# A change to a kernel

A Trainium2 kernel in raw Bass. Each change is traced through the code before it is run; then its result is given, and at the end why.

## The inputs

From the reference program:

~~~python
D_MODEL = 1024
BATCH = 1
SEQ = 256
DEPTH = 1
CTX_LEN = 256
GRID_W = 64
EPS = 1e-6
NEG_INF = -1e30
GDN_HEADS = 4
GDN_DK = 128
GDN_DV = 128
GDN_QKV = GDN_HEADS * (2 * GDN_DK + GDN_DV)
GDN_WIDTH = GDN_HEADS * GDN_DV
SHORT_CONV = 5
CHUNK = 64
ATT_HEADS = 8
ATT_KV_HEADS = 2
ATT_GROUP = ATT_HEADS // ATT_KV_HEADS
ATT_HD = 64
ATT_WIDTH = ATT_HEADS * ATT_HD
ATT_KV_WIDTH = ATT_KV_HEADS * ATT_HD
WINDOW = 128
ATT_BLOCK = 128
ROPE_BASE = 10000.0
AXIS_DIM = ATT_HD // 2
STATE_SIZES = (GDN_QKV, 2 * GDN_HEADS, 2 * GDN_HEADS, ATT_KV_WIDTH, ATT_KV_WIDTH)
REST_SIZES = (GDN_WIDTH, ATT_WIDTH, ATT_WIDTH, D_MODEL, D_MODEL)
N_STATE = GDN_QKV + 4 * GDN_HEADS + 2 * ATT_KV_WIDTH
N_IN = N_STATE + GDN_WIDTH + 2 * ATT_WIDTH + 2 * D_MODEL
DEPTH_2 = 2
HEAD_DIM = 64
SB_HEADS = 4
DIL_HEADS = 4
HGRN_HEADS = 4
HGRN_DK = 128
HGRN_DV = 128
SB_WIDTH = SB_HEADS * HEAD_DIM
DIL_WIDTH = DIL_HEADS * HEAD_DIM
HGRN_WIDTH = HGRN_HEADS * HGRN_DV
D_FF = 2816
QBLK = 128
def setup_inputs(seed=0):
    out = dict(first_inputs(seed))
    for name, value in second_inputs(seed + 1).items():
        if name != "x":
            out[name + "_2"] = value
    return out
def setup_inputs(seed=0):
    import zlib
    import numpy as np
    out = dict(_drawn_inputs(seed))
    spreads = {}
    factors = {'ctx': 3.569,
     'c_ctx': 2.724,
     'norm_w': 8.0,
     'b_mod': 8.0,
     'a_log': 3.439,
     'gdn_norm_w': 30.193,
     'q_norm_w': 8.0,
     'k_norm_w': 8.0,
     'sink': 8.0,
     'q_norm_g_2': 200.0,
     'k_norm_g_2': 200.0,
     'hgrn_norm_g_2': 200.0,
     'hgrn_lb_logits_2': 27.327,
     'b_mod_2': 4.63,
     'ffn1_w_gate_2': 4.77,
     'ffn1_w_up_2': 4.473,
     'ffn1_w_down_2': 4.448,
     'ffn2_w_gate_2': 5.649,
     'ffn2_w_up_2': 5.085,
     'ffn2_w_down_2': 5.113}
    for name, (base, spread) in spreads.items():
        noise = np.random.default_rng([zlib.crc32(name.encode()), seed]).standard_normal(out[name].shape)
        drawn = base * np.exp(spread * noise) if base else spread * noise
        out[name] = jnp.asarray(drawn.astype(out[name].dtype))
    for name, factor in factors.items():
        out[name] = (out[name] * factor).astype(out[name].dtype)
    return out
~~~

## The kernel

This version passes the check below. Parts that the changes do not touch are left out, as marked.

~~~python
import concourse.bass as bass
from concourse import mybir
from contextlib import ExitStack
import numpy as np
T, D, P = 256, 1024, 128
FF = 2816
NEG = -1e30
CONST_PARTS = [("ident", 128), ("U", 7 * 128), ("Uinc", 128), ("Linc", 128), ("ones", 128),
               ("stadd", 128), ("stmul", 128), ("stlow", 128), ("win", 512), ("dcnt", 512), ("dadd", 512),
               ("r1c", 128), ("r1s", 128), ("r2c", 128), ("r2s", 128)]
def const_table():
    i = np.arange(128)
# ... lines 13 to 46 left out
ALU, ACT, AX = mybir.AluOpType, mybir.ActivationFunctionType, mybir.AxisListType
# ... lines 48 to 58 left out
class Lane:
    def __init__(self, e, sem, steps):
        self.e, self.sem, self.steps, self.n, self.known = e, sem, steps, 0, {}
    def wait_ge(self, *keys):
        want = {}
        for key in keys:
            for sem, n in self.steps.of(key):
                want[id(sem)] = (sem, max(n, want.get(id(sem), (sem, 0))[1]))
        for sem, n in want.values():
            if self.known.get(id(sem), 0) < n:
                self.known[id(sem)] = n
                self.e.wait_ge(sem, n)
    def done(self, ins, *keys):
        self.n += 1
        ins.then_inc(self.sem, 1)
        for key in keys:
            self.steps.note(key, self.sem, self.n)
    def op(self, ins, *keys):
        self.done(ins, *keys)
        self.known[id(self.sem)] = self.n
        self.e.wait_ge(self.sem, self.n)
    def fence(self, name):
        self.steps.note(("fence", name), self.sem, self.n)
        self.wait_ge(("fence", name))
def run(*threads):
    live = list(threads)
    while live:
        for t in list(live):
            if next(t, live) is live:
                live.remove(t)
def tick(t, n=1):
    for _ in range(n):
        next(t, None)
# ... lines 92 to 105 left out
def over(a, b):
    return a.unsqueeze(1).broadcast_to([128, b, a.shape[-1]])
# ... lines 108 to 114 left out
class Store:
    def __init__(self, nc, ctx, I, steps):
        self.nc, self.ctx, self.I, self.steps = nc, ctx, I, steps
# ... lines 118 to 124 left out
        self.C, at = {}, 0
# ... lines 126 to 130 left out
        self.bc = self.sb("bc", [128, 800])
        self.misc = self.sb("misc", [128, 680])
        self.X = self.sb("X", [128, 2, 1024])
        self.gates = self.sb("gates", [128, 4, 1024])
# ... lines 135 to 148 left out
    def sb(self, name, shape):
        return self.ctx.enter_context(self.nc.sbuf_tensor(name, shape, f32))
    def sbr(self, name, shape):
        return self.ctx.enter_context(self.nc.sbuf_tensor(name, shape, f32r))
    def sem(self, name):
        return self.ctx.enter_context(self.nc.semaphore(name))
# ... lines 155 to 183 left out
    def place(self):
        I, small, take = self.I, self.small, self.take
        self.half, self.epsc, self.onec = small(16), small(1), small(1)
# ... lines 187 to 189 left out
        rows, head = self.rows, CONST_PARTS[0][1]
# ... lines 191 to 211 left out
        self.w_gdn, self.w_qn, self.w_kn = bcast(I["gdn_norm_w"][0], 128), bcast(I["q_norm_w"][0], 64), bcast(I["k_norm_w"][0], 64)
# ... lines 213 to 225 left out
        self.KB, self.VB = take(4, 128), take(4, 128)
        mark = self.at
        self.QT, self.KT, self.KTOK, self.VTOK = take(4, 256), take(4, 512), take(4, 4, 128), take(4, 4, 128)
        after = self.at
# ... lines 230 to 234 left out
        self.S = take(2, 512)
        self.ZA, self.QB, self.ZB = take(2, 512), take(2, 512), take(2, 512)
# ... lines 237 to 252 left out
        self.QR, self.TMP, self.KBT = take(2, 4, 128), take(512), take(512)
# ... lines 254 to 266 left out
        self.ssb, self.rsb = small(16), small(16)
# ... lines 268 to 286 left out
class Tensor(Lane):
    def __init__(self, e, sem, M):
        super().__init__(e, sem, M.steps)
        self.M, self.held, self.turn, self.sums = M, {}, {}, "mods"
# ... lines 291 to 298 left out
        self.M.banks[key] = b
# ... lines 300 to 302 left out
    def tr(self, o, in_):
        return self.e.transpose(o, in_, self.M.C["ident"])
# ... lines 305 to 312 left out
        self.M, self.slots = M, 0
    def fetch(self, key, src, a, b):
        M, n = self.M, self.slots
        self.slots += 1
        M.slots[key] = (n, a, b)
# ... lines 318 to 329 left out
class Chunk:
    def __init__(self, n, w, c0, k, out, bias, plus=0.0, gate=None):
        self.n, self.w, self.c0, self.k, self.out, self.bias, self.plus, self.gate = n, w, c0, k, out, bias, plus, gate
def chunks(M):
    wm, n = M.I["w_mod"][0], 0
    M.mods = {}
    M.gbias = {}
    def gate(w, c0, k, gi, src, after):
        nonlocal n
        out = []
        for hf in range(2):
            out.append(Chunk(n, w, c0 + hf * 512, k, M.gates[:, gi, hf * 512:hf * 512 + 512], None,
                             gate=(gi, src, after, ("gbias", gi, n - hf), hf)))
            n += 1
# ... lines 344 to 350 stand in the diff
        for l, part in parts:
            w, bcl = M.I["w_mod_2"][l], M.cols[:, 1 + l, 0:72]
            if part % 3 == 2:
                gi = (1 + 3 * l + part // 3) % 4
                out += gate(w, part * 1024, 2, gi, M.I["b_mod_2"][l, part * 1024:(part + 1) * 1024], ends[part] if l else free.get(part))
                continue
# ... lines 357 to 361 left out
    done = [M.mods["first"]] + [M.mods[s] for s in ((0, 0), (0, 2), (1, 0)) if s < (l, sub)]
    return done[-1][-1].n
def sp_mods(sp, cs):
    M = sp.M
    for c in cs:
        if c.gate and c.gate[4] == 0:
            gi, src, after, key, _ = c.gate
            if after is not None:
                sp.wait_ge(after)
            sp.e.dma_start(M.gates[:, gi, :], src.partition_broadcast(128)).then_inc(M.s_gate[gi], 16)
# ... lines 372 to 379 left out
def pe_mod_sums(pe, c, pool):
    M, a = pe.M, pe.M.accs[:, c.n % 2, :]
    b = pe.bank(("modps", c.n), pool)
    pe.wait_ge(("mod sum", c.n))
    if c.gate:
        ins = pe.mm(b, M.C["ones"], a)
    else:
        for j in range(4):
            ins = pe.mm(b[:, j:j + 1], a[:, j * 128:(j + 1) * 128], M.C["ones"][:, 0:1])
    pe.done(ins, ("modps", c.n))
def pe_mods(pe, cs):
    before = None
# ... lines 392 to 396 left out
        before = c
# ... lines 398 to 400 left out
    M, a = v.M, v.M.accs[:, c.n % 2, :]
    key, w = ("mod", c.n, kt // 4), M.cvec[c.k][:, kt:kt + 1]
    src = M.slot(key)[:, kt % 4, :]
# ... lines 404 to 410 left out
def v_mod_end(v, c):
    M, key = v.M, ("modps", c.n)
# ... lines 413 to 415 left out
        v.done(v.e.tensor_tensor(c.out, M.ps(key), c.out, ALU.add), ("free", key))
    else:
        v.done(v.e.scalar_tensor_tensor(c.out, M.ps(key)[:, 0:4], c.plus, c.bias, ALU.add, ALU.add), ("free", key))
def v_mods(v, cs):
    before = None
# ... lines 421 to 426 left out
        before = c
# ... lines 428 to 430 left out
    M = a.M
    for dst, src in M.loads[name]:
# ... lines 433 to 435 left out
    M = a.M
# ... lines 437 to 444 left out
    for name, src, dst, ss in (("x", M.X, M.XN, M.ssx), ("ctx", M.CTXT, M.CN, M.ssc)):
        for b in range(2):
            a.done(a.e.activation(dst[:, b, :], src[:, b, :], ACT.Square, accum_out=ss[:, b:b + 1]), ("ss", name))
    for name, src, dst, rs in (("x", M.X, M.XN, M.rsx), ("ctx", M.CTXT, M.CN, M.rsc)):
# ... lines 449 to 454 left out
    M = v.M
# ... lines 456 to 465 left out
def pool_setup(g):
    M = g.M
    g.wait_ge(("half",))
# ... lines 469 to 472 left out
    M = pe.M
# ... lines 474 to 480 left out
    M = pe.M
# ... lines 482 to 506 left out
    M = v.M
# ... lines 508 to 514 left out
        v.done(v.e.tensor_tensor(M.mc1[:, k, :], col, M.cols[:, 1, 72:88], ALU.add), ("free", ("ccol",)), ("mc1 raw", k))
# ... lines 516 to 519 left out
    M = pe.M
# ... lines 521 to 527 left out
def act_h(a):
    M = a.M
    a.wait_ge(("mc1",))
    for k in range(8):
        a.wait_ge(("h", k))
        a.done(a.e.activation(M.H[:, k, 0:256], M.ps(("h", k))[:, 0:256], ACT.Identity, bias=M.mc1[:, 1, k:k + 1],
                            scale=M.mc1[:, 1, 8 + k:9 + k]), ("h ctx", k), ("free", ("h", k)))
def v_h(v):
    M = v.M
# ... lines 537 to 555 left out
def squares(M, name, j):
# ... lines 557 to 560 left out
    M, w_ = pe.M, WIDTH[name]
# ... lines 562 to 566 left out
def pe_tokens(pe, i, src, *after):
    for blk in range(4):
        b = pe.bank(("tok", i, blk), "low")
        pe.wait_ge(*after)
        for h in range(4):
            ins = pe.tr(b[:, HS[h]], src[:, h, blk * 128:(blk + 1) * 128])
        pe.done(ins, ("tok", i, blk))
def pe_state(pe, mods):
    M, H = pe.M, pe.M.H
    pe.sums = "mod3"
    for blk in range(4):
# ... lines 578 to 583 left out
    for i, (name, ch, j) in enumerate(SERIAL):
        key, w_ = ("wq", name, j // 2), WIDTH[name]
# ... lines 586 to 590 left out
        if i == 0:
            b = pe.bank(("gsum",), "low")
            pe.wait_ge(("gg",), ("in", "tab"))
            for m, masks in enumerate((("Uinc", "Linc"), ("stlow", "stmul"), ("ones", "ones"))):
                for d, mask in enumerate(masks):
                    ins = pe.mm(b[:, m * 32 + d * 16:m * 32 + d * 16 + 16], M.C[mask], M.GG[:, :, d * 4:d * 4 + 4])
# ... lines 597 to 606 left out
        tick(mods, 2)
# ... lines 608 to 610 left out
    M = a.M
# ... lines 612 to 617 left out
    M = a.M
# ... lines 619 to 622 left out
def act_rms(a, name, rs):
    for j in range(4):
        a.wait_ge(("sq", name, j if name == "k" else j | 1))
        a.done(a.e.activation(rs[:, j, :], squares(a.M, name, j), ACT.Ln, bias=a.M.epsc), ("ln", name),
               ("free", ("sqb", name, j * WIDTH[name] // 512)))
    a.wait_ge(("ln", name))
    a.done(a.e.activation(flat(rs), flat(rs), ACT.Exp, scale=-0.5), ("rs", name))
def act_tokens(a, i, dst):
    for blk in range(4):
        key = ("tok", i, blk)
        a.wait_ge(key)
        a.done(a.e.activation(dst[:, blk, :, :].rearrange("p h d -> p (h d)"), a.M.ps(key), ACT.Copy), ("free", key), ("tok out", i))
def act_state(a):
    M = a.M
# ... lines 637 to 639 left out
    a.op(a.e.activation(M.tA, M.GG, ACT.Abs))
    a.op(a.e.activation(M.tA, M.tA, ACT.Exp, scale=-1.0))
# ... lines 642 to 647 stand in the diff
    for m, o in enumerate((M.EGC, M.EDEC, M.EGL)):
        for d in range(2):
# ... lines 650 to 662 left out
    M = a.M
# ... lines 664 to 667 left out
    M = v.M
# ... lines 669 to 680 left out
def v_normed(v, name, dst, rs, scale):
    v.wait_ge(("rs", name))
    for j in range(4):
        v.done(v.e.scalar_tensor_tensor(dst[:, j, :], dst[:, j, :], scale, rs[:, j, :], ALU.mult, ALU.mult), ("normed", name))
def v_state(v, mods):
    M = v.M
    for blk in range(4):
# ... lines 688 to 691 left out
        v.done(v.e.tensor_copy(M.KB[:, blk, :], ps[:, 16:144]), ("kvb",))
        v.done(v.e.tensor_copy(M.VB[:, blk, :], ps[:, 144:272]), ("free", key), ("kvb",))
    v.wait_ge(("gb", 3), ("in", "bc"))
    v.op(v.e.tensor_tensor(M.GG, M.GB[:, :, 8:16], over(M.w_dtb, 4), ALU.add), ("graw",))
# ... lines 696 to 698 left out
    v.done(v.e.scalar_tensor_tensor(M.GG, M.GG, -1.0, over(M.ea, 4), ALU.mult, ALU.mult), ("gg",))
    v.wait_ge(("beta",))
    v.done(v.e.tensor_scalar(M.NBETA, M.BETA, -1.0, None, ALU.mult), ("nbeta",))
    for i in range(12):
# ... lines 703 to 710 left out
        tick(mods, 2)
def pool_state(g):
# ... lines 713 to 718 stand in the diff
            g.wait_ge(("silu", i0 + j), ("sq", name, j - 2), ("sq", "k", 3 - (j + 1) % 2) if name == "q" else ("sq", name, j - 2))
            g.done(g.e.tensor_tensor(M.SQ[j % 2][:, 0:w_], src[:, j, :], src[:, j, :], ALU.mult), ("square", name, j))
# ... lines 721 to 723 left out
def pool_masks(g, n0, n1):
    M = g.M
    g.wait_ge(("gg",), ("in", "tab"))
    for n in range(n0, n1):
        s, blk, d, turned = DECAYS[n]
        mask = M.C["stmul"] if turned else M.C["stlow"] if d == 0 else M.C["Linc"]
        g.wait_ge(("dec", n - 4))
        g.done(g.e.tensor_tensor(heads(M.ET[n % 4]), overh(mask), overt(M.GG[:, 2 * s + blk, d * 4:d * 4 + 4]), ALU.mult), ("et", n))
def pool_delta(g):
    M = g.M
# ... lines 734 to 738 left out
    g.wait_ge(("tok", 1, 3), ("normed", "k"), ("normed", "q"))
# ... lines 740 to 744 left out
    for n, mask in ((4, "Uinc"), (6, "Uinc"), (8, "Linc"), (9, "Linc")):
        g.wait_ge(("kqm raw", n))
# ... lines 747 to 764 stand in the diff
    return [(d, 2 * s + (c if d == 0 else 1 - c), (c if d == 0 else 1 - c)) for d in range(2)]
def sp_tok(sp, key, w, c0):
# ... lines 767 to 770 left out
    M = pe.M
    bs = [pe.bank((key, blk), pool) for blk in range(2)]
    for kt in range(8):
        src = (key, "w", kt // 4)
        pe.wait_ge(src)
        for blk in range(2):
# ... lines 777 to 784 left out
def sp_rest(sp, part):
    for n in part:
        yield from sp_tok(sp, ("rest", n), sp.M.I["w_in"][0], 1808 + n * 512)
def pe_rest(pe, part):
    for n in part:
        yield from pe_tok(pe, ("rest", n), 256, "mods" if n == 0 else "rest")
def act_rest(a, n, *after):
    M = a.M
    name, o0, fn = REST[n]
    dst = {"ZA": M.ZA, "QB": M.QB, "ZB": M.ZB, "GA": M.GA, "GBm": M.GBm}[name]
    a.wait_ge((("rest", n),), *after)
    for blk in range(2):
        key = (("rest", n), blk)
        a.done(a.e.activation(dst[:, blk, o0:o0 + 512], M.ps(key), fn), ("rest out", n), ("free", key))
def sp_delta(sp, mods):
# ... lines 800 to 805 stand in the diff
        ins = pe.mm(b[col:col + width, at * width:(at + 1) * width], lhsT, rhs)
    pe.done(ins, key)
def pe_decay(pe, n):
    M = pe.M
    s, blk, d, turned = DECAYS[n]
# ... lines 811 to 820 left out
    rhs = M.C["Linc"] if turned else M.C["Uinc"] if d == 0 else M.C["stmul"]
# ... lines 822 to 824 left out
def pe_delta(pe, mods):
    M = pe.M
# ... lines 827 to 829 left out
    for blk in range(2):
# ... lines 831 to 835 left out
    for n in range(4, 10):
        pe_decay(pe, n)
        if n in (5, 7):
            tick(fill, 1)
    tick(fill, 12)
# ... lines 841 to 851 left out
    tick(fill, 1)
    tick(mods, 4)
# ... lines 854 to 867 left out
    tick(fill, 1)
    tick(mods, 8)
# ... lines 870 to 882 left out
    for n, (s, c) in enumerate(STEPS):
        first, ends = n == 0, n == 3
        for d, blk, ch in orders(s, c) if not first else ():
# ... lines 886 to 890 left out
        tick(fill, 1)
        for d, blk, ch in orders(s, c):
            b = pe.bank(("vn", n, d), "chain")
            pe.wait_ge(("rhs", n, d), ("x6 out", s), ("vb1",), ("tok out", 1))
            for h in range(4):
                if first:
                    rhs = M.VTOK[:, blk, h, :] if d == 0 else M.VB1[:, blk, h, :]
                else:
# ... lines 899 to 904 stand in the diff
                ins = pe.mm(b[:, HS[h]], M.QT[:, h, ch * 128:(ch + 1) * 128], M.S[:, d, HS[h]])
            pe.done(ins, ("qs", n, d))
        tick(fill, 1)
        for d, blk, ch in orders(s, c):
            if not ends:
# ... lines 910 to 914 left out
        tick(fill, 1)
        for d, blk, ch in orders(s, c) if s == 1 else ():
# ... lines 917 to 921 left out
    run(fill)
def act_delta(a):
    M = a.M
# ... lines 925 to 930 stand in the diff
        a.done(a.e.activation(blocks(M.F, b, 0, b), turned(M.TX, b, 0), ACT.Copy), ("blocks",))
    for s in range(2):
# ... lines 933 to 960 left out
def v_substitute(v):
    M = v.M
# ... lines 963 to 966 left out
    for k in range(31, 0, -1):
        w_ = 32 - k
        if w_ < 3:
            t = M.TS[:, 0:k * w_].rearrange("p (c r) -> p c r", r=k)
            v.op(v.e.tensor_tensor(t, M.AT[:, k, 0:k].unsqueeze(1).broadcast_to([128, w_, k]),
                                   M.XS[:, k, k:32].unsqueeze(2).broadcast_to([128, w_, k]), ALU.mult))
            x = M.XS[:, 0:k, k:32].rearrange("p r c -> p c r")
        else:
            t = M.TS[:, 0:k * w_].rearrange("p (r c) -> p r c", c=w_)
            v.op(v.e.tensor_tensor(t, M.AT[:, k, 0:k].unsqueeze(2).broadcast_to([128, k, w_]),
                                   M.XS[:, k, k:32].unsqueeze(1).broadcast_to([128, k, w_]), ALU.mult))
# ... lines 978 to 986 left out
def v_triangles(v, n0, n1):
    M = v.M
    v.wait_ge(("nbeta",), ("in", "tab"))
    for n in range(n0, n1):
        s, blk, d, turn = DECAYS[n]
# ... lines 992 to 997 left out
        if turn:
            continue
        v.wait_ge(("dd", n), ("kk", blk4))
        for h in range(4):
# ... lines 1002 to 1008 stand in the diff
    v_substitute(v)
    for s in range(2):
        key = ("y5", s, 1)
        tick(mods, 4 - 2 * s)
# ... lines 1013 to 1015 left out
    for s in range(2):
        key, m0, m1 = ("x5", s, 1), slice(s * 16, s * 16 + 8), slice(s * 16 + 8, s * 16 + 16)
        tick(mods, 4 - 4 * s)
# ... lines 1019 to 1022 left out
        v.done(v.e.tensor_copy(M.F[96:128, m1, 64:96], ps[96:128, 8:16, :]), ("x5 out", s, 1), ("free", key))
    for s in range(2):
        key = ("y6", s, 1)
        tick(mods, 3 - 2 * s)
# ... lines 1027 to 1029 left out
    for s in range(2):
        key = ("x6", s, 1)
        tick(mods, 2 - 2 * s)
# ... lines 1033 to 1035 left out
    for n, (s, c) in enumerate(STEPS):
        first, ends = n == 0, n == 3
        for d, blk, ch in orders(s, c) if not first else ():
            key = ("ks", n, d)
            v.wait_ge(key, ("negb",), ("vb1",), ("tok out", 1), ("vn", n - 1, d))
            src = M.VTOK if d == 0 else M.VB1
# ... lines 1042 to 1048 stand in the diff
            if d == 0:
                v.done(v.e.tensor_tensor(heads(M.VN[:, d, :]), heads(M.ps(key)), overt(M.BETA[:, blk, 0:4]), ALU.mult),
                       ("vnew", n, d), ("free", key))
            else:
                v.done(v.e.tensor_copy(M.VN[:, d, :], M.ps(key)), ("vnew", n, d), ("free", key))
        for d, blk, ch in orders(s, c) if s == 1 else ():
# ... lines 1055 to 1058 left out
            for h in range(4):
                eg = M.EGC[:, blk, d * 4 + h:d * 4 + h + 1]
                if c == 0:
                    ins = v.e.tensor_scalar(M.O[:, ch, HS[h]], M.ps(key)[:, HS[h]], eg, None, ALU.mult)
# ... lines 1063 to 1069 stand in the diff
                v.wait_ge(key)
                if first:
                    v.done(v.e.tensor_copy(M.S[:, d, :], M.ps(key)), ("state", n, d), ("free", key))
# ... lines 1073 to 1076 left out
                                                        M.ps(key)[:, HS[h]], ALU.mult, ALU.add), ("state", n, d), ("free", key))
        for d, blk, ch in orders(s, c) if s == 1 else ():
# ... lines 1079 to 1087 stand in the diff
    M = v.M
    t3 = tmp[:, 0:nh * hd].rearrange("p (h d) -> p h d", d=hd)
    for b in range(nb):
        x3 = xv[:, b, :].rearrange("p (h d) -> p h d", d=hd)
        v.op(v.e.tensor_tensor(t3, x3, x3, ALU.mult))
        v.op(v.e.tensor_reduce(M.ssb[:, b * nh:(b + 1) * nh], t3, AX.X, ALU.add))
    v.op(v.e.tensor_scalar(M.ssb[:, 0:nb * nh], M.ssb[:, 0:nb * nh], 1.0 / hd, 1e-6, ALU.mult, ALU.add), ("hms", name))
def pool_rstd(g, name, n):
    M = g.M
    g.wait_ge(("hms", name))
    g.done(g.e.tensor_tensor(M.rsb[:, 0:n], M.ssb[:, 0:n], M.half[:, 0:n], ALU.pow), ("hrs", name))
def v_head_norm(v, name, xv, nb, nh, hd, wv, tmp, *keys):
    M = v.M
    v_squares(v, name, xv, nb, nh, hd, tmp)
    v.wait_ge(("hrs", name))
    for b in range(nb):
# ... lines 1104 to 1119 stand in the diff
    M = pe.M
    pe.wait_ge(("roped",))
    for t4 in range(4):
        b = pe.bank(("qbt", t4), "att")
        for blk in range(2):
            ins = pe.tr(b[:, blk * 128:(blk + 1) * 128], M.QR[:, blk, t4, :])
        pe.done(ins, ("qbt", t4))
    b = pe.bank(("kbt",), "att")
    for j, blk in enumerate(ORDER):
        ins = pe.tr(b[:, j * 128:(j + 1) * 128], M.KB[:, blk, :])
    pe.done(ins, ("kbt",))
    yield
    def scores(u):
        blk, kv = UNITS[u]
        base = 64 * kv
        pe.wait_ge(("turned",))
        for t4 in range(4):
            b = pe.bank(("sc", u, t4), "att")
            pe.done(pe.mm(b, M.QBT[base:base + 64, t4, blk * 128:(blk + 1) * 128], M.KBT[base:base + 64, :]), ("sc", u, t4))
            if t4 % 2:
                yield
        yield
    def values(u):
        blk, kv = UNITS[u]
        base = 64 * kv
        for t4 in range(4):
            b = pe.bank(("pt", u, t4), "att")
            pe.wait_ge(("soft", u))
            for j in range(4):
                ins = pe.tr(b[:, j * 128:(j + 1) * 128], M.SM[u % 2][:, t4, j * 128:(j + 1) * 128])
            pe.done(ins, ("pt", u, t4))
            if t4 % 2:
                yield
        bo = pe.bank(("bo", u), "bo")
        for t4 in range(4):
            pe.wait_ge(("pt out", u, t4))
            for j in range(4):
                ins = pe.mm(bo[:, t4 * 64:t4 * 64 + 64], M.PT[t4][:, j * 128:(j + 1) * 128], M.VB[:, ORDER[j], base:base + 64],
                            j == 0, j == 3)
            pe.done(ins, ("pv", u, t4))
            if t4 % 2:
# ... lines 1161 to 1166 left out
def act_attention(a):
    M = a.M
    for t4 in range(4):
        a.wait_ge(("qbt", t4))
        a.done(a.e.activation(M.QBT[:, t4, :], M.ps(("qbt", t4))[:, 0:256], ACT.Copy), ("free", ("qbt", t4)))
# ... lines 1172 to 1174 left out
    def scores(u):
        sm, (mx, nm, den, es) = M.SM[u % 2], M.smalls[u % 2]
        a.wait_ge(("ob", u - 2))
        for t4 in range(4):
            a.wait_ge(("sc", u, t4))
            a.done(a.e.activation(sm[:, t4, 256:512], M.ps(("sc", u, t4))[:, 256:512], ACT.Copy, scale=0.125), ("sm ctx", u, t4))
            if t4 % 2:
# ... lines 1182 to 1184 left out
        for t4 in range(4):
            a.done(a.e.activation(sm[:, t4, :], sm[:, t4, :], ACT.Exp, bias=nm[:, t4:t4 + 1], accum_out=den[:, t4:t4 + 1]), ("soft", u))
        yield
    def values(u):
        for t4 in (1, 3):
            a.wait_ge(("pt", u, t4), ("pv", u - 1, t4))
            a.done(a.e.activation(M.PT[t4], M.ps(("pt", u, t4)), ACT.Copy), ("pt out", u, t4), ("free", ("pt", u, t4)))
# ... lines 1192 to 1194 left out
    yield from scores(0)
    for u in range(4):
# ... lines 1197 to 1233 stand in the diff
    def scores(u):
        blk, kv = UNITS[u]
        sm, (mx, nm, den, es) = M.SM[u % 2], M.smalls[u % 2]
        v.wait_ge(("ob", u - 2))
        for t4 in range(4):
            v.wait_ge(("sm ctx", u, t4))
            v.op(v.e.scalar_tensor_tensor(sm[:, t4, 0:256], M.ps(("sc", u, t4))[:, 0:256], 0.125, M.C["win"][:, blk * 256:(blk + 1) * 256],
                                          ALU.mult, ALU.add), ("free", ("sc", u, t4)))
            if t4 % 2:
                yield
        sk = M.w_sink[:, kv * 4:kv * 4 + 4]
        v.op(v.e.tensor_reduce(mx, sm, AX.X, ALU.max))
# ... lines 1246 to 1252 left out
    def values(u):
        blk, kv = UNITS[u]
        den = M.smalls[u % 2][2]
        for t4 in (0, 2):
            v.wait_ge(("pt", u, t4), ("pv", u - 1, t4))
            v.done(v.e.tensor_copy(M.PT[t4], M.ps(("pt", u, t4))), ("pt out", u, t4), ("free", ("pt", u, t4)))
# ... lines 1259 to 1261 left out
        v.done(v.e.tensor_tensor(M.OB[:, blk, kv * 256:kv * 256 + 256].rearrange("p (h d) -> p h d", d=64),
                                 M.ps(("bo", u))[:, 0:256].rearrange("p (h d) -> p h d", d=64),
                                 den.unsqueeze(2).broadcast_to([128, 4, 64]), ALU.mult), ("ob", u), ("free", ("bo", u)))
# ... lines 1265 to 1270 left out
def pe_turn(pe, name, src, nb, nk, pool="all", *after):
    M = pe.M
    for k in range(nk):
        b = pe.bank(("turn", name, k), pool)
        pe.wait_ge(*after)
        for j in range(nb):
# ... lines 1277 to 1279 left out
def act_turn(a, name, dst, nb, nk, *keys):
    M = a.M
    for k in range(nk):
        key = ("turn", name, k)
        a.wait_ge(key)
        a.done(a.e.activation(dst[:, k, :], M.ps(key)[:, 0:nb * 128], ACT.Copy), ("free", key), *keys)
# ... lines 1286 to 1290 left out
    M = pe.M
    bs = [[pe.bank(("o", name, blk, hf), "outx") for hf in range(2)] for blk in range(2)]
    for blk, kt in [(b_, k_) for k_ in range(nk - 4) for b_ in range(2)] + [(b_, k_) for b_ in range(2) for k_ in range(nk - 4, nk)]:
# ... lines 1294 to 1307 left out
    I = sp.M.I
# ... lines 1309 to 1312 left out
    M = pe.M
    yield from pe_rest(pe, [5, 6])
    yield from pe_turn(pe, "ya", M.O, 2, 4, "rest", ("ya gated",))
    for blk in range(2):
# ... lines 1317 to 1326 left out
    M = a.M
# ... lines 1328 to 1333 left out
def v_beside(v):
    M = v.M
# ... lines 1336 to 1338 left out
    v.wait_ge(("rest out", 0))
# ... lines 1340 to 1342 left out
    for blk in range(2):
        for hf in range(2):
            c, key = slice(hf * 512, hf * 512 + 512), ("o", "a", blk, hf)
            v.wait_ge(key, ("rest out", 3), ("rest out", 4))
            v.done(v.e.tensor_tensor(M.GA[:, blk, c], M.GA[:, blk, c], M.ps(key), ALU.mult), ("free", key), ("ga",))
            yield
def v_merge(v):
    M = v.M
    v.wait_ge(("rest out", 2), ("ob", 0), ("ob", 1), ("ob", 2), ("ob", 3))
    v.done(v.e.tensor_tensor(M.OB, M.OB, M.ZB, ALU.mult), ("yb gated",))
    for blk in range(2):
        v.wait_ge(("o", "b", blk), ("rest out", 5), ("rest out", 6))
        for hf in range(2):
            c, key = slice(hf * 512, hf * 512 + 512), ("o", "b", blk, hf)
            v.done(v.e.tensor_tensor(M.GBm[:, blk, c], M.GBm[:, blk, c], M.ps(key), ALU.mult), ("free", key), ("gb mul", blk))
# ... lines 1358 to 1360 left out
    M = pe.M
# ... lines 1362 to 1368 left out
    M = a.M
# ... lines 1370 to 1372 left out
    M = a.M
# ... lines 1374 to 1380 left out
    M = v.M
# ... lines 1382 to 1392 left out
    for l, src in ((0, e4), (1, p4)):
# ... lines 1394 to 1411 left out
    M = v.M
# ... lines 1413 to 1447 left out
def act_join(a, l, sub):
    M = a.M
    for blk in range(2):
        for hf in range(2):
            a.wait_ge(("x", l, sub, blk, hf), ("modps", chunks_before(M, l, sub)), ("ss", l, sub, blk - 1))
            a.done(a.e.activation(M.accs[:, hf, :], M.X[:, blk, hf * 512:hf * 512 + 512], ACT.Square,
                                  accum_out=M.ss4[:, 2 * blk + hf:2 * blk + hf + 1]), ("ss", l, sub, blk))
def pool_join(g, l, sub):
    M = g.M
    for blk in range(2):
# ... lines 1458 to 1460 left out
    M = pe.M
    for blk in range(2):
        for half in range(2):
# ... lines 1464 to 1469 left out
    M, m, key = v.M, v.M.mc2[l], ("modin", l, sub, blk, 0)
# ... lines 1471 to 1475 left out
def act_modulated(a, l, sub, blk):
    M, m, key = a.M, a.M.mc2[l], ("modin", l, sub, blk, 1)
    cs, cc = 24 * sub, 24 * sub + 8
    a.wait_ge(key)
    for k in range(4, 8):
        a.done(a.e.activation(M.H[:, k, blk * 128:(blk + 1) * 128], M.ps(key)[:, HS[k % 4]], ACT.Identity, bias=m[:, cs + k:cs + k + 1],
                              scale=m[:, cc + k:cc + k + 1]), ("free", key), ("h", l, sub, blk, 1))
# ... lines 1483 to 1499 left out
    I, name = sp.M.I, "ffn1" if sub == 0 else "ffn2"
# ... lines 1501 to 1551 left out
def act_ffn(a, l, sub):
    M = a.M
# ... lines 1554 to 1559 left out
    def high(blk, half):
        k, t = slice(4 * half, 4 * half + 4), slice(blk * 128, blk * 128 + 128)
        a.wait_ge(("h", l, sub, blk, half))
# ... lines 1563 to 1588 left out
    M = g.M
# ... lines 1590 to 1593 left out
def v_ffn(v, l, sub, work):
    M = v.M
    SG = spare(M)
    def emit(p):
        n, key, r0, rn, wd_, ends = p
# ... lines 1599 to 1602 left out
    def low(blk, half):
        k, t = slice(4 * half, 4 * half + 4), slice(blk * 128, blk * 128 + 128)
        v.wait_ge(("hhi", l, sub, blk, half))
# ... lines 1606 to 1628 left out
    M = pe.M
# ... lines 1630 to 1656 left out
        for blk in range(2):
# ... lines 1658 to 1702 left out
    M = pe.M
# ... lines 1704 to 1715 left out
def act_projections(a, l):
    M = a.M
# ... lines 1718 to 1723 left out
                a.done(a.e.activation(dst[:, j, :], M.ps(key)[:, 0:256], ACT.Copy), ("free", key), ("out", l, flag))
            yield
    for _, name in TOKS:
# ... lines 1727 to 1729 left out
        a.wait_ge((("tok", l, name),), *([("heads", l, "q" if name == "va" else "k")] if name in ("va", "vd") else []))
# ... lines 1731 to 1733 left out
def v_projections(v, l):
    M = v.M
# ... lines 1736 to 1740 left out
                v.done(v.e.tensor_copy(M.QH[:, j, :], M.ps(key)[:, 0:256]), ("free", key), ("out", l, "qh"))
            yield
    for _, name in TOKS:
        for _ in range(3):
            yield
        if name in ("va", "vd"):
            dst, c0, c1 = (M.QD, 256, 512) if name == "va" else (M.KD2, 0, 256)
            v.wait_ge((("tok", l, name),))
# ... lines 1749 to 1754 left out
def second(M, lv):
    hw = 1 << lv
# ... lines 1757 to 1762 left out
    M = pe.M
# ... lines 1764 to 1766 left out
    for blk in range(2):
# ... lines 1768 to 1789 left out
    for blk in range(2):
# ... lines 1791 to 1798 left out
def act_recurrence(a, l):
    M = a.M
# ... lines 1801 to 1803 left out
    a.done(a.e.activation(D0, D0, ACT.Ln, bias=M.onec), ("rln", l, 0))
# ... lines 1805 to 1807 left out
    a.done(a.e.activation(D1, D1, ACT.Ln, bias=M.onec), ("rln", l, 1))
# ... lines 1809 to 1816 left out
    for lv in range(8):
        hw = 1 << lv
        D, G = M.DX[lv % 2], M.GC
# ... lines 1820 to 1835 left out
    for blk in range(2):
        a.wait_ge(("ro", l, blk), ("sca", l, 6))
        for h in range(4):
            a.done(a.e.activation(M.M1[blk][:, HS[h]], M.ps(("ro", l, blk))[:, HS[h]], ACT.Square,
                                  accum_out=M.ssb[:, blk * 4 + h:blk * 4 + h + 1]), ("squares", l))
    yield
def v_recurrence(v, l):
    M = v.M
# ... lines 1844 to 1866 left out
    def decayed(lv):
        hw = 1 << lv
        D = M.DX[lv % 2]
# ... lines 1870 to 1875 left out
    def masked(lv):
        hw = 1 << lv
# ... lines 1878 to 1883 left out
    for blk in range(2):
# ... lines 1885 to 1896 left out
    v.wait_ge(("squares", l))
    v.op(v.e.tensor_scalar(M.ssb[:, 0:8], M.ssb[:, 0:8], 1.0 / 128, 1e-6, ALU.mult, ALU.add), ("hms", ("y", l)))
    yield
    v.wait_ge(("hrs", ("y", l)))
    for blk in range(2):
# ... lines 1902 to 1906 left out
def pool_level(g, l, lv):
    M = g.M
    hw, D, G = 1 << lv, M.DX[lv % 2], M.GC
# ... lines 1910 to 1917 left out
    else:
        d4, g4 = chunks64(D), chunks64(G)
        ends = lambda c: g4[:, :, c, 63:64].broadcast_to([128, 4, 64])
# ... lines 1921 to 1925 left out
    M = g.M
# ... lines 1927 to 1944 left out
    M = pe.M
# ... lines 1946 to 1975 left out
def pe_turned(pe, l, kp, *after):
    M = pe.M
    b = pe.bank(("turn", l, kp), "sd")
    pe.wait_ge(*after)
    for k in range(2):
        for blk in range(2):
# ... lines 1982 to 1985 left out
    M, key = a.M, ("turn", l, kp)
    a.wait_ge(key, ("lq", l, 7), ("diag", l, 1))
    a.done(a.e.activation(M.YT[:, 2 * kp:2 * kp + 2, :], M.ps(key).rearrange("p (k t) -> p k t", k=2), ACT.Copy), ("free", key), ("yt", l, kp))
def act_stick(a, l):
    M = a.M
# ... lines 1991 to 1993 left out
        a.done(a.e.activation(M.Z[:, h, :], M.ps(key)[:, 0:384], ACT.Copy, scale=0.125), ("free", key), ("z out", l))
    a.wait_ge(("z out", l))
    a.op(a.e.activation(M.EE, M.Z, ACT.Abs))
    a.op(a.e.activation(M.EE, M.EE, ACT.Exp, scale=-1.0))
    a.done(a.e.activation(M.EE, M.EE, ACT.Ln, bias=M.onec), ("ln1", l))
# ... lines 1999 to 2007 left out
    M = v.M
# ... lines 2009 to 2020 left out
        v.done(v.e.tensor_tensor(M.Z[:, h, :], M.Z[:, h, :], M.ps(key)[:, 0:384], ALU.subtract), ("free", key), ("less tail", l))
# ... lines 2022 to 2032 left out
    M = pe.M
    for name, src in (("q", M.QD), ("k", M.KD2)):
# ... lines 2035 to 2043 left out
    for qb in range(2):
# ... lines 2045 to 2055 left out
    M = pe.M
    for qb, hs in ((0, (0, 1, 2, 3)), (1, (0, 1)), (1, (2, 3))):
# ... lines 2058 to 2065 left out
    M = pe.M
    b = pe.bank(("dbo", l), "dbo")
    for qb in range(2):
# ... lines 2069 to 2075 left out
    M = a.M
# ... lines 2077 to 2081 left out
        a.done(a.e.activation(dst, M.ps(key).rearrange("p (k t) -> p k t", k=2), ACT.Copy), ("free", key), ("dturned", l, name))
# ... lines 2083 to 2085 left out
    for qb in range(2):
# ... lines 2087 to 2091 left out
    M = a.M
    for qb, hs in ((0, (0, 1, 2, 3)), (1, (0, 1)), (1, (2, 3))):
# ... lines 2094 to 2097 left out
def v_dilated(v, l):
    M = v.M
# ... lines 2100 to 2102 left out
    for name, x, w in (("q", M.QD, M.w_qg[l]), ("k", M.KD2, M.w_kg[l])):
        x3 = x.rearrange("p b (h d) -> p (b h) d", d=64)
        x4 = x.rearrange("p b (h d) -> p b h d", d=64)
        x5 = x.rearrange("p b (h s f) -> p b h s f", h=4, s=2)
        t3 = M.TM.rearrange("p (n d) -> p n d", d=64)
# ... lines 2108 to 2112 left out
        v.wait_ge(("hrs", (name, l)))
# ... lines 2114 to 2119 left out
        v.wait_ge(("rope half", l, name))
# ... lines 2121 to 2125 left out
    for qb in range(2):
# ... lines 2127 to 2134 left out
        v.done(v.e.tensor_tensor(sm, sm, mx.unsqueeze(2).broadcast_to([128, 4, nk]), ALU.subtract), ("dless", l, qb))
    yield
    yield
    for qb in range(2):
        sm, den, nk = M.SM2[qb], M.smalls[qb][2], 128 * (qb + 1)
        v.wait_ge(("dexp", l, qb))
        v.op(v.e.tensor_tensor(sm, sm, over(M.C["dcnt"][:, qb * 256:qb * 256 + nk], 4), ALU.mult), ("dprob", l, qb))
        v.op(v.e.tensor_reduce(den, sm, AX.X, ALU.add))
# ... lines 2143 to 2172 left out
def v_mixer(v, l):
# ... lines 2174 to 2180 left out
    for qb in range(2):
        v.done(v.e.tensor_tensor(M.Y[:, qb, 256:512].rearrange("p (h d) -> p h d", d=64),
                                 M.ps(("dbo", l))[:, qb * 256:qb * 256 + 256].rearrange("p (h d) -> p h d", d=64),
                                 M.smalls[qb][2].unsqueeze(2).broadcast_to([128, 4, 64]), ALU.mult), ("free", ("dbo", l)), ("yd", l))
SUBS = [(l, sub) for l in range(2) for sub in range(3)]
def sync_program(sp):
# ... lines 2187 to 2198 left out
    sp.e.dma_start(M.O_DRAM.rearrange("o (b p) d -> p (o b) d", p=128), M.X[:, :, :]).then_inc(M.s_out, 16)
    sp.e.wait_ge(M.s_out, 16)
def tensor_program(pe):
# ... lines 2202 to 2205 left out
    pe.fence("h")
    mods = pe_mods(pe, M.mods["first"])
    pe_state(pe, mods)
# ... lines 2209 to 2215 stand in the diff
    for l, sub in SUBS:
        pe_turn_in(pe, l, sub)
# ... lines 2218 to 2221 left out
def vector_program(v):
# ... lines 2223 to 2226 left out
    v.fence("h")
# ... lines 2228 to 2231 left out
    v.fence("delta")
    run(v_attention(v), slow(v_beside(v), 2), mods)
# ... lines 2234 to 2241 left out
def scalar_program(a):
# ... lines 2243 to 2245 left out
    a.fence("h")
# ... lines 2247 to 2249 left out
    a.fence("delta")
    run(act_attention(a), slow(act_beside(a), 2))
# ... lines 2252 to 2258 left out
def pool_program(g):
    pool_setup(g)
    g.fence("h")
    pool_state(g)
    pool_delta(g)
    g.fence("delta")
# ... lines 2265 to 2324 left out
~~~

## The check

Each version is built for the chip and then run in the instruction-level simulator with its race detector on. The run must end, and the outputs must be finite and agree with the reference within bounds. A version can fail by a data race, a semaphore race, a deadlock, NaN or inf, wrong values, a read of memory that it has not written, or a refusal by the build. The simulator fills memory that was never written with NaN and refuses most reads of bytes that still belong to an earlier tile.

## Change 1, to the kernel above

~~~diff
--- before.py
+++ after.py
@@ -344,7 +344,7 @@
         return out
     M.mods["first"] = gate(wm, 2048, 0, 0, M.I["b_mod"][0, 2048:3072], None)
     ends = {2: ("residual", "first"), 5: ("residual", 0, 0), 8: ("residual", 0, 1)}
-    free = {5: ("fence", "delta"), 8: ("fence", "delta")}
+    free = {2: ("fence", "delta"), 5: ("fence", "delta"), 8: ("fence", "delta")}
     for key, parts in (("first", [(0, p) for p in range(3)]), ((0, 0), [(0, p) for p in range(3, 8)]),
                        ((0, 2), [(0, 8)] + [(1, p) for p in range(3)]), ((1, 0), [(1, p) for p in range(3, 8)]), ((1, 2), [(1, 8)])):
         out = M.mods.setdefault(key, [])
@@ -642,6 +642,7 @@
     a.done(a.e.activation(M.tB, M.tA, ACT.Ln, bias=M.onec), ("soft",))
     a.wait_ge(("in", "bc"))
     a.done(a.e.activation(M.ea, M.w_alog, ACT.Exp), ("ea",))
+    act_head_squares(a, "kb", M.KB, 4, 2, ("kvb",))
     act_padded(a, 0)
     a.wait_ge(("gsum",))
     bv = M.ps(("gsum",))[:, 0:96].rearrange("p (m d b h) -> p m d b h", m=3, d=2, h=4)
@@ -713,6 +714,8 @@
     M = g.M
     for c in M.CB:
         g.done(g.e.memset(c, 0.0), ("cb clear",))
+    g.wait_ge(("in", "tab"), ("in", "bc"))
+    run(pool_heads(g, "kb", M.KB, 4, 2, M.w_kn, (2, 3)))
     for name, i0, src in (("k", 0, M.KT), ("q", 8, M.QT)):
         for j in range(4):
             w_ = WIDTH[name]
@@ -747,18 +750,20 @@
         for k in range(2):
             t = M.KQM[:, KQ[n], k, :].rearrange("p (h t) -> p h t", h=2)
             g.done(g.e.tensor_tensor(t, t, over(M.C[mask], 2), ALU.mult), ("kqm",))
-    g.wait_ge(("tok out", 1))
+    g.wait_ge(("tok out", 1), ("head squares", "qb"))
     for blk in range(4):
         g.done(g.e.tensor_tensor(M.VB1[:, blk, :, :], M.VTOK[:, blk, :, :], overt(M.BETA[:, blk, 4:8]), ALU.mult), ("vb1",))
     g.wait_ge(("negc",))
     g.done(g.e.tensor_tensor(M.NEGC[:, :, 4:8], M.NEGC[:, :, 4:8], M.BETA[:, :, 4:8], ALU.mult), ("negb",))
+    queries = pool_heads(g, "qb", M.QB, 2, 8, M.w_qn, (0, 1), M.QR)
+    tick(queries)
     for n, (s, c) in enumerate(STEPS[:3]):
         for d, blk, ch in orders(s, c):
             g.wait_ge(("x6 out", 1), ("kd", n - 1, d), ("tok out", 0))
             g.done(g.e.tensor_tensor(heads(M.KD[:, d, :]), M.KTOK[:, blk, :, :], overt(M.EDEC[:, blk, d * 4:d * 4 + 4]), ALU.mult),
                    ("kdec", n, d))
-        if n < 2:
-            pool_rstd(g, ("kb", "qb")[n], 8 + 8 * n)
+        if n == 0:
+            run(queries)
 KQ = {4: 0, 6: 2, 8: 1, 9: 3}
 STEPS = [(s, c) for s in range(2) for c in range(2)]
 def orders(s, c):
@@ -800,6 +805,7 @@
     run(sp_rest(sp, [1, 2, 0, 3]))
     tick(mods, 16)
     run(sp_rest(sp, [4]))
+    tick(mods, 8)
 def pe_blocks(pe, key, col, pairs, width):
     b = pe.bank(key, "chain")
     for at, lhsT, rhs in pairs:
@@ -899,6 +905,7 @@
                     rhs = M.RHS[:, d, HS[h]]
                 ins = pe.mm(b[:, HS[h]], F[:, first_m(s, ch, d) + h, :], rhs)
             pe.done(ins, ("vn", n, d))
+        tick(mods, 3)
         for d, blk, ch in orders(s, c) if s == 1 else ():
             b = pe.bank(("qs", n, d), "chain")
             for h in range(4):
@@ -925,6 +932,7 @@
     act_tokens(a, 1, M.VTOK)
     act_decays(a, 4, 10)
     act_rest(a, 1, ("dd read", 9), ("dd read", 7))
+    act_head_squares(a, "qb", M.QB, 2, 8, ("rest out", 1), ("hrs", "kb"))
     act_rest(a, 2)
     a.wait_ge(("tx",), ("clear",))
     for b in range(4):
@@ -1002,7 +1010,7 @@
             v.done(v.e.scalar_tensor_tensor(M.B[:, m0 + h, :], M.ps(("kk", blk4))[:, HS[h]], M.NBETA[:, blk4, d * 4 + h:d * 4 + h + 1],
                                             M.DD[n % 4][:, HS[h]], ALU.mult, ALU.mult), ("b",), ("dd read", n), ("free", ("kk", blk4)))
 def v_delta(v, mods):
-    M, prep = v.M, v_prepare(v)
+    M = v.M
     v_normed(v, "q", M.QT, M.RSQ, 128 ** -0.5)
     v_triangles(v, 4, 10)
     v.wait_ge(("b",), ("dd read", 9))
@@ -1042,7 +1050,7 @@
             for h in range(4):
                 v.done(v.e.scalar_tensor_tensor(M.RHS[:, d, HS[h]], M.ps(key)[:, HS[h]], M.NEGC[:, blk, d * 4 + h:d * 4 + h + 1],
                                                 src[:, blk, h, :], ALU.mult, ALU.add), ("rhs", n, d), ("free", key))
-        tick(prep, 1)
+        tick(mods, 1)
         for d, blk, ch in orders(s, c):
             key = ("vn", n, d)
             v.wait_ge(key, ("kd", n - 1, d), ("ov", n - 1, d))
@@ -1063,7 +1071,7 @@
                 else:
                     ins = v.e.scalar_tensor_tensor(M.O[:, ch, HS[h]], M.ps(key)[:, HS[h]], eg, M.O[:, ch, HS[h]], ALU.mult, ALU.add)
                 v.done(ins, ("free", key), ("o raw", n, d))
-        tick(prep, 2)
+        tick(mods, 1)
         for d, blk, ch in orders(s, c):
             key = ("kd", n, d)
             if not ends:
@@ -1079,9 +1087,6 @@
             key = ("ov", n, d)
             v.wait_ge(key, ("o raw", n, d))
             v.done(v.e.tensor_tensor(M.O[:, ch, :], M.O[:, ch, :], M.ps(key), ALU.add), ("free", key), ("o", n, d))
-        if not ends:
-            tick(prep, 1)
-    run(prep)
 ORDER = [2, 3, 0, 1]
 UNITS = [(blk, kv) for blk in range(2) for kv in range(2)]
 def v_squares(v, name, xv, nb, nh, hd, tmp):
@@ -1104,16 +1109,42 @@
         x3 = xv[:, b, :].rearrange("p (h d) -> p h d", d=hd)
         v.op(v.e.tensor_tensor(x3, x3, M.rsb[:, b * nh:(b + 1) * nh].unsqueeze(2).broadcast_to([128, nh, hd]), ALU.mult))
         v.op(v.e.tensor_tensor(x3, x3, over(wv, nh), ALU.mult), *keys)
-def v_rope(v, src, nh, c_, s_, ax, tmp):
-    hw = 32 // ax
-    x4 = src.rearrange("p (h a f) -> p h a f", h=nh, a=2 * ax)
-    t4 = tmp[:, 0:nh * 64].rearrange("p (h a f) -> p h a f", h=nh, a=2 * ax)
-    s3 = s_.rearrange("p (a f) -> p a f", a=2 * ax)
-    for i in range(2 * ax):
-        v.op(v.e.tensor_tensor(t4[:, :, i, :], x4[:, :, i ^ 1, :], s3[:, i, :].unsqueeze(1).broadcast_to([128, nh, hw]), ALU.mult))
-    x3 = src.rearrange("p (h d) -> p h d", d=64)
-    v.op(v.e.tensor_tensor(x3, x3, over(c_, nh), ALU.mult))
-    return x3, tmp[:, 0:nh * 64].rearrange("p (h d) -> p h d", d=64)
+def act_head_squares(a, name, xv, nb, nh, *after):
+    M, n = a.M, 0
+    a.wait_ge(*after)
+    for b in range(nb):
+        for h in range(nh):
+            a.done(a.e.activation(M.gates[:, 3, n * 64:n * 64 + 64], xv[:, b, h * 64:h * 64 + 64], ACT.Square,
+                                  accum_out=M.ssb[:, n:n + 1]), ("head squares", name))
+            n += 1
+    a.wait_ge(("head squares", name))
+    a.done(a.e.activation(M.ssb[:, 0:n], M.ssb[:, 0:n], ACT.Identity, bias=M.epsc, scale=1.0 / 64), ("hms", name))
+def pool_heads(g, name, xv, nb, nh, wv, roped, out=None):
+    M = g.M
+    g.wait_ge(("hms", name))
+    g.op(g.e.tensor_tensor(M.rsb[:, 0:nb * nh], M.ssb[:, 0:nb * nh], M.half[:, 0:nb * nh], ALU.pow), ("hrs", name))
+    for b in range(nb):
+        x3 = xv[:, b, :].rearrange("p (h d) -> p h d", d=64)
+        g.op(g.e.tensor_tensor(x3, x3, M.rsb[:, b * nh:(b + 1) * nh].unsqueeze(2).broadcast_to([128, nh, 64]), ALU.mult))
+        g.op(g.e.tensor_tensor(x3, x3, over(wv, nh), ALU.mult))
+    tmp = M.gates[:, 1, :].rearrange("p (b n) -> p b n", b=2)[:, :, 0:nh * 64]
+    for blk in range(2):
+        c_, s_ = M.C["r1c"][:, blk * 64:blk * 64 + 64], M.C["r1s"][:, blk * 64:blk * 64 + 64].rearrange("p (a f) -> p a f", a=4)
+        x, t4 = xv[:, roped[blk], :], tmp[:, blk, :].rearrange("p (h a f) -> p h a f", h=nh, a=4)
+        x4, x3 = x.rearrange("p (h a f) -> p h a f", h=nh, a=4), x.rearrange("p (h d) -> p h d", d=64)
+        for i in range(4):
+            g.op(g.e.tensor_tensor(t4[:, :, i, :], x4[:, :, i ^ 1, :], s_[:, i, :].unsqueeze(1).broadcast_to([128, nh, 16]), ALU.mult))
+        g.op(g.e.tensor_tensor(x3, x3, over(c_, nh), ALU.mult))
+    yield
+    for blk in range(2):
+        x3, t3 = (t.rearrange("p (h d) -> p h d", d=64) for t in (xv[:, roped[blk], :], tmp[:, blk, :]))
+        if out is None:
+            g.op(g.e.tensor_tensor(x3, x3, t3, ALU.add), ("roped",))
+            continue
+        for kv in range(2):
+            g.done(g.e.tensor_tensor(out[:, blk, :, kv * 64:kv * 64 + 64], x3[:, kv * 4:kv * 4 + 4, :], t3[:, kv * 4:kv * 4 + 4, :], ALU.add),
+                   ("roped",))
+    yield
 def pool_attention(g):
     pool_rstd(g, "o", 8)
 def pe_attention(pe):
@@ -1197,37 +1228,6 @@
         if u < 3:
             yield from scores(u + 1)
         yield from values(u)
-def v_prepare(v):
-    M = v.M
-    wq, wk = M.w_qn, M.w_kn
-    for name, xv, nb, nh, wv in (("kb", M.KB, 4, 2, wk), ("qb", M.QB, 2, 8, wq)):
-        if name == "qb":
-            v.wait_ge(("rest out", 1))
-        t3 = M.TMP[:, 0:nh * 64].rearrange("p (h d) -> p h d", d=64)
-        for b in range(nb):
-            x3 = xv[:, b, :].rearrange("p (h d) -> p h d", d=64)
-            v.op(v.e.tensor_tensor(t3, x3, x3, ALU.mult))
-            v.op(v.e.tensor_reduce(M.ssb[:, b * nh:(b + 1) * nh], t3, AX.X, ALU.add))
-            if nh == 8 or b % 2:
-                yield
-        v.op(v.e.tensor_scalar(M.ssb[:, 0:nb * nh], M.ssb[:, 0:nb * nh], 1.0 / 64, 1e-6, ALU.mult, ALU.add), ("hms", name))
-        yield
-        v.wait_ge(("hrs", name))
-        for b in range(nb):
-            x3 = xv[:, b, :].rearrange("p (h d) -> p h d", d=64)
-            v.op(v.e.tensor_tensor(x3, x3, M.rsb[:, b * nh:(b + 1) * nh].unsqueeze(2).broadcast_to([128, nh, 64]), ALU.mult))
-            v.op(v.e.tensor_tensor(x3, x3, over(wv, nh), ALU.mult))
-            if nh == 8 or b % 2:
-                yield
-    for blk in range(2):
-        c_, s_ = M.C["r1c"][:, blk * 64:blk * 64 + 64], M.C["r1s"][:, blk * 64:blk * 64 + 64]
-        x3, t3 = v_rope(v, M.QB[:, blk, :], 8, c_, s_, 2, M.TMP)
-        for kv in range(2):
-            v.op(v.e.tensor_tensor(M.QR[:, blk, :, kv * 64:kv * 64 + 64], x3[:, kv * 4:kv * 4 + 4, :], t3[:, kv * 4:kv * 4 + 4, :], ALU.add))
-        yield
-        x3, t3 = v_rope(v, M.KB[:, 2 + blk, :], 2, c_, s_, 2, M.TMP)
-        v.op(v.e.tensor_tensor(x3, x3, t3, ALU.add), ("roped",))
-        yield
 def v_attention(v):
     M = v.M
     yield
@@ -2209,7 +2209,6 @@
     pe_delta(pe, mods)
     pe.fence("delta")
     pe.sums = "row"
-    tick(mods, 4)
     run(pe_attention(pe), slow(pe_beside(pe), 2), mods)
     pe.sums = "mods"
     pe_merge(pe)
~~~

### Trace

1. The diff, hunk by hunk.
- `chunks`: the layer-0 part-2 gate load (gi=1) now waits for `("fence","delta")`.
- `act_state`: adds KB head squares (junk in gates[3], sums in ssb).
- `pool_state`: runs all of `pool_heads` for KB before the k squares.
- `pool_delta`: VB1 also waits for `("head squares","qb")`. The query generator is ticked before the KD loop and finished at n=0.
- `sp_delta`: adds `tick(mods, 8)`. `pe_delta`: adds `tick(mods, 3)` per step.
- `act_delta`: adds QB squares after rest 1.
- `v_delta`: prep is replaced by two `tick(mods, 1)` per step.
- `v_rope` and `v_prepare` are removed; `act_head_squares` and `pool_heads` are new. The post-fence PE `tick(mods, 4)` is removed.

2. Gate slot arithmetic. `gi = (1 + 3*l + part//3) % 4` gives 1, 2, 3 for layer 0 parts 2, 5, 8. The Pool scratch is gates[1] and the ACT junk is gates[3]. Does a DMA land on the scratch? Part 2 now waits for the delta fence through `if after is not None: sp.wait_ge(after)`. Part 8 already did. Layer 1 waits for residual steps. Both scratch uses come before the Pool and ACT delta fences, so those lines close the DMA overlap.

3. Can the new SP wait block weights that delta needs? "first" holds the gate pair, parts 0 and 1, then the part-2 gate: eight 512-column chunks if each part makes two, numbers 0 to 7. The wait sits at chunk 6. Printed DVE ticks: 12*2=24 in state; 4+2+4+0+3+1+2+0=16 in delta before the steps; 2*4=8 new. The total is 48. PE: 24, then 4+8, then 3*4=12, also 48. SP prints 16+8 in delta; its state ticks are left out. At eight ticks per chunk, 48 ends chunk 5 exactly, and chunk 6 is first touched after the fence. The yields of `v_mods`, `pe_mods` and `sp_mods` are left out, but three engines growing by one chunk fits that boundary. On SP the added ticks stand after `run(sp_rest(sp, [4]))`, so the last printed delta weight is already queued.

4. DVE against PE inside the steps. DVE makes ticks 41+2n and 42+2n in step n; PE makes 37+3n to 39+3n after issuing `("vn", n, d)`. Could DVE wait for a chunk-4 sum that PE issues only after a later vn? PE tick 41 falls in n=1. DVE's n=1 ticks are 43 and 44, issued after rhs 1, so a wait there is satisfiable. A wait placed in DVE tick 41 or 42 would instead need PE past vn 1, which itself needs DVE's later vnew and rhs. The position of `v_mod_end` in the chunk is in left-out lines. This stays a risk, not a finding.

5. PE banks. The new modps may ask for a bank in the steps while `pe_rest` uses pool "mods" for rest 0. `pe_state` sets `pe.sums = "mod3"`. Whether pe_delta changes it is left out, as are the pools, so no conflict is shown.

6. KB path. DVE writes KB and notes `("kvb",)` before its gate arithmetic. ACT waits for it, makes eight squares into gates[3][0:512] and ssb[0:8], waits for `("head squares","kb")`, then scales to `("hms","kb")`. Pool waits for hms, so KB is changed only after all ACT reads. Values: Identity(sum/64 + epsc), then pow with half; the removed code used 1/64 and 1e-6. The constant stored in epsc is left out; its use in the norms' Ln fits eps.

7. Does the early Pool wait make a cycle? Pool issues the CB memsets first, so padding on ACT can proceed. ACT's chain to hms is Abs, Exp, Ln, ea and KB squares, placed before `act_padded` and gsum; its inputs are DVE work and the `("in", "bc")` loads. Pool's `g.wait_ge(("in", "tab"), ("in", "bc"))` needs loads only. No printed edge from ACT's prefix needs a Pool result after the memsets.

8. QB path. `act_head_squares(a, "qb", ...)` waits for `("rest out", 1)`, the last QB writer, and `("hrs", "kb")`, after which Pool no longer reads ssb[0:8]. It fills 16*64=1024 junk columns, all of gates[3], and no more. Pool overwrites rsb in its own stream: each `op` waits for its own completion, so the kb multiplies are finished.

9. What else lives in gates[3]? The older delta fence on parts 5 and 8 suggests scratch in gates[2:4]. The added `("head squares", "qb")` wait before VB1 fits VB1 (4*512=2048 words) living there, and that wait would order the junk before it. Junk for kb precedes the Pool masks because Pool has waited for hms kb. The placement itself is left out.

10. Does Pool's VB1 wait cycle? It needs ACT past act_rest 1, which needs PE's rest-1 fill and `("dd read", 9)` and 7 from DVE; `pe_delta` ticks the fill before its steps, and DVE's triangles come before its steps. Pool's masks and KQM work is already issued.

11. Rope shapes. KB: tmp[:, blk, 0:128] viewed as 2x4x16. QB: 512 columns viewed as 8x4x16. Index `i ^ 1` swaps pairs with a=4, the same as the removed 2*ax with ax=2, and hw=16 matches. Every write to t4 is an `op`, and x is multiplied by c_ only after the four cross reads. The final adds write QR[:, blk, :, kv*64:...], shape [128,4,64] on both sides. The two blocks have separate halves of gates[1], and kb has finished adding before qb starts. All operands are SBUF, as GpSimd requires.

12. QR timing. QR was written by DVE in n=2 and is now written by Pool at n=0, after `("x6 out", 1)`. Its place (`take(2, 4, 128)`) follows left-out mark resets. TMP beside it was already used from n=0, which suggests dead bytes there. PE reads QR after `("roped",)`, noted by the last Pool adds, and after the fence.

13. Waits lost with `v_prepare`: rest out 1, now on ACT; hrs, now Pool's own op. DVE's later "o" norm reuses ssb and rsb after the fence.

14. Weighing. No printed line shows a fault. The riskiest new access is the ACT junk in gates[3] against VB1, closed by `g.wait_ge(("tok out", 1), ("head squares", "qb"))`. The residual risk is a hang between mod ticks and the state steps. The forecast is that it passes.

Verdict before the run: it passes the check (chance of passing: 70 in 100).

### Result

The version passed the check. It also gave the right result on a Trainium2 chip.

## Why change 1 passed

A near version failed with a data race:

~~~text
RaceCondition: Single-core race (core 0)
WRITE(gates) without proper synchronization with prior op WRITE(gates) which is Activation instruction #121, but this WRITE is only synchronized with Activation instructions through #118.
Prior Instruction I-10486 : ACT Activation wait:S[s_pool_done]>=5 out=[dt.float32@gates_set+3072:[[4096, 128], [1, 64]], dt.float32@misc_set+447:[[680, 128], [1, 1]]] in=[dt.float32@arena_set+23584:[[25856, 128], [1, 64]], 0, 1, 0] func=ActivationFunctionType.Square  update:S[s_act_done]++1
[cut]
~~~

From that version to this one:

~~~diff
--- before.py
+++ after.py
@@ -751,5 +751,5 @@
             t = M.KQM[:, KQ[n], k, :].rearrange("p (h t) -> p h t", h=2)
             g.done(g.e.tensor_tensor(t, t, over(M.C[mask], 2), ALU.mult), ("kqm",))
-    g.wait_ge(("tok out", 1))
+    g.wait_ge(("tok out", 1), ("head squares", "qb"))
     for blk in range(4):
         g.done(g.e.tensor_tensor(M.VB1[:, blk, :, :], M.VTOK[:, blk, :, :], overt(M.BETA[:, blk, 4:8]), ALU.mult), ("vb1",))
~~~

The most fragile place is `M.gates[:, 3, ...]`. `act_head_squares` dumps its Square results there, 16 × 64 = 1024 columns for QB, and other data uses the same bytes. The wait `g.wait_ge(("tok out", 1), ("head squares", "qb"))` before the VB1 products keeps Pool behind all sixteen squares.

The near version differs only in lacking that second key. Its message names the earlier write: an ACT Square at gates offset 3072 = 3 × 1024, 64 wide. Its `s_pool_done>=5` matches the QB call's `("hrs", "kb")` wait. It is #121, while the later write to gates was synchronised only through #118. `("tok out", 1)` comes from `act_tokens(a, 1, M.VTOK)`, issued before `act_rest(a, 1, ...)` and the QB squares, so it cannot cover them.

The message cuts off the later writer. It is likely Pool's VB1 product, since the differing wait guards it; VB1's placement is in left-out lines.

The deciding rule is that two engines writing the same bytes need a semaphore wait that covers the earlier write. The message enforces it, and the Trainium skill's architecture overview calls unsynchronised access a real hazard. The version with the wait also gave the right result on the chip; no chip run of the near version is shown.

The trace in hindsight. Step 9 decided it, with step 8's 1024 columns.

Step 3, "three engines growing by one chunk": before the fence PE gains 4 × 3 = 12 ticks, not 8; only net of the removed `tick(mods, 4)` is it 8.

Step 12, "QR was written by DVE in n=2": the old generator wrote block 0 at tick 11, in n=2, and block 1 at tick 13, in n=3.

Steps 3, 4 and 5 left tick boundaries, a possible hang and PSUM banks open on left-out lines; step 9 guessed VB1's place and step 12 QR's. The pass settles that this build neither hangs nor raises a reported bank conflict or overlap there. The near message supports step 9's guess that VB1 shares gates[3], without naming the writer.

To carry over. When an activation is run only for its accumulator output, treat its discarded main output as a real write, and check that the next engine to write those scratch bytes waits for the last such activation rather than an earlier one.
